# Conditioned transformer block: two gated FFNs, three-branch attention and retention

A Trainium2 kernel in Tile, and a series of changes to it. Each change is traced through the code, then its result is given.

The kernel runs 256 tokens of width 2048 through a gated feed-forward layer, a mixer of three-branch attention and retention, and a second feed-forward layer, each modulated from `c`. `run` walks the list `items`: weight pieces arrive by DMA in `raw` tiles, `prep` splits each one marked `"w"` into a high part on ScalarE and a low part on VectorE, and `unit` forms three matmuls per K tile and token half into `acc` banks (for one chunk `mx` banks) in PSUM. Pieces marked `"a"` are reduced on VectorE into `aacc` tiles and yield `mod` and `gt`. Follow-up work such as transposes and softmax steps waits in the queue `micro`, from which one entry is popped after each `"w"` piece. Tag slots and semaphore waits derived from the accesses to each tile order the engines.

## The inputs

The reference program's inputs, by name, type and shape:

~~~text
x: float32 [1, 256, 2048]
c: float32 [1, 2048]
w_ada: float32 [1, 2048, 18432]
b_ada: float32 [1, 18432]
g_norm: float32 [1, 3, 2048]
w_ffn_gate: float32 [1, 2, 2048, 5632]
w_ffn_up: float32 [1, 2, 2048, 5632]
w_ffn_down: float32 [1, 2, 5632, 2048]
w_in: float32 [1, 2048, 15408]
g_qk: float32 [1, 4, 128]
cmp_pos: float32 [1, 2, 32, 128]
cmp_w1: float32 [1, 2, 4096, 128]
cmp_b1: float32 [1, 2, 128]
cmp_w2: float32 [1, 2, 128, 128]
ret_gn_gain: float32 [1, 8, 256]
w_proj_nsa: float32 [1, 2048, 2048]
w_proj_ret: float32 [1, 2048, 2048]
w_out: float32 [1, 2048, 2048]
~~~

## The kernel

This version passes the check below.

~~~python
import math
from collections import deque
from contextlib import ExitStack
import numpy as np
import concourse.bass as bass
import concourse.tile as tile
from concourse import mybir
from concourse._compat import with_exitstack
F32 = mybir.dt.float32
F32R = mybir.dt.float32r
AF = mybir.ActivationFunctionType
ALU = mybir.AluOpType
AX = mybir.AxisListType
PSUM = bass.MemoryType.PSUM
P = 128
D = 2048
KT = D // P
S = 256
DFF = 5632
NCH = 512
EPS = 1e-6
TINY = float(np.finfo(np.float32).tiny)
HEADS, GROUPS, DH = 16, 4, 128
NCMP = (S - 32) // 16 + 1
RH, DK, DV = 8, 128, 256
O_KV, O_GL = 2048, 5120
O_QR, O_KR, O_VR, O_GR, O_GA, O_GB = 5168, 6192, 7216, 9264, 11312, 13360
RAW, PREP, AHEAD = 6, 3, 6
SLOPES = [2.0 ** (-8.0 * (i + 1) / HEADS) for i in range(HEADS)]
C_ID, C_D, C_BC, C_MC, C_END = 0, 128, 384, 384 + 2 * HEADS * NCMP, 384 + 2 * HEADS * NCMP + 2 * NCMP
def constants():
    k = np.zeros((P, C_END), np.float64)
    k[:, C_ID:C_ID + P] = np.eye(P)
    q, j = np.arange(P)[:, None], np.arange(S)[None, :]
    dist = P + q - j
    k[:, C_D:C_D + S] = np.where(dist >= 0, dist, 1e32)
    t = np.arange(S).reshape(2, P).T[:, :, None]
    start = 16 * np.arange(NCMP)[None, None, :]
    valid = start + 31 <= t
    sl = np.array(SLOPES)[None, None, :, None]
    bias = -sl * (t - (start + 15.5))[:, :, None, :]
    k[:, C_BC:C_MC] = np.where(valid[:, :, None, :], bias, -1e30).reshape(P, -1)
    k[:, C_MC:C_END] = valid.reshape(P, -1)
    lg = np.log1p(-np.exp2(-5.0 - np.arange(RH)))
    diff = np.arange(S)[None, :] - np.arange(P)[:, None]
    dec = np.where(diff[:, None, :] >= 0, np.exp(lg[None, :, None] * np.maximum(diff, 0)[:, None, :]), 0.0)
    return k.astype(np.float32), (dec * DK ** -0.5).astype(np.float32)
@with_exitstack
def block_kernel(ctx: ExitStack, tc: tile.TileContext, I, konst, decay, out):
    nc = tc.nc
    x_d = I["x"][0]
    ctx.enter_context(tc.manual_schedule())
    cp = ctx.enter_context(tc.tile_pool(name="cp", bufs=1))
    wp = ctx.enter_context(tc.tile_pool(name="wp", bufs=PREP))
    ap_ = ctx.enter_context(tc.tile_pool(name="ap", bufs=9))
    tp = ctx.enter_context(tc.tile_pool(name="tp", bufs=2))
    sp = ctx.enter_context(tc.tile_pool(name="sp", bufs=3))
    pp = ctx.enter_context(tc.tile_pool(name="pp", bufs=4, space=PSUM))
    def act_hi(dt=F32R):
        return ap_.tile([P, 4, S], dt, tag="ahi", name="ahi")
    def act_lo(dt=F32R):
        return ap_.tile([P, 4, S], dt, tag="alo", name="alo")
    def t4(shape=(P, 2, NCH)):
        return tp.tile(list(shape), F32, tag="t4", name="t4", bufs=8)
    def t2(shape=(P, NCH), dt=F32):
        return tp.tile(list(shape), dt, tag="t2", name="t2", bufs=6)
    def small(n, tag):
        return sp.tile([P, n], F32, tag=tag, name=tag)
    def mx(shape=(P, NCH)):
        return pp.tile(list(shape), F32, tag="mx", name="mx")
    def accb():
        return pp.tile([P, NCH], F32, tag="acc", name="accb")
    items, micro = [], deque()
    def weights(src, nk, n, fn):
        items.append(("w", src, nk, n, fn))
    def push(*fns):
        micro.extend(fns)
    def drain():
        while micro:
            f = micro.popleft()
            if f:
                f()
    def split(raw_ap, hi_ap, lo_ap):
        nc.scalar.activation(hi_ap, raw_ap, AF.Copy)
        nc.vector.tensor_tensor(lo_ap, raw_ap, hi_ap.bitcast(F32), op=ALU.subtract)
    def run():
        stream = [it for it in items if it[0] in "wa"]
        raws, split_, st = {}, {}, {"dma": 0, "prep": 0, "w": 0}
        def dma():
            i = st["dma"]
            _, src, nk, n, _ = stream[i]
            raw = wp.tile([P, 2 * NCH], F32, tag="raw", name="raw", bufs=RAW)
            raws[i] = raw
            dst = raw[:, :nk * n].rearrange("p (a n) -> p a n", a=nk)
            if len(src.shape) == 4:
                s = src.shape[2]
                dst = dst.rearrange("p a (s n) -> p a s n", s=s)
                for a in range(nk):
                    nc.sync.dma_start(dst[:, a], src[:, a])
            else:
                nc.sync.dma_start(dst, src)
            st["dma"] += 1
        def prep():
            i = st["prep"]
            kind, _, nk, n, fn = stream[i]
            raw = raws.pop(i)
            if kind == "w":
                hi = wp.tile([P, 2 * NCH], F32R, tag="whi", name="whi")
                lo = wp.tile([P, 2 * NCH], F32R, tag="wlo", name="wlo")
                split(raw[:, :nk * n], hi[:, :nk * n], lo[:, :nk * n])
                split_[i] = (hi[:, :nk * n].rearrange("p (a n) -> p a n", a=nk),
                             lo[:, :nk * n].rearrange("p (a n) -> p a n", a=nk))
                st["w"] += 1
            else:
                fn(raw[:, :nk * n].rearrange("p (a n) -> p a n", a=nk))
            st["prep"] += 1
            if st["dma"] < len(stream):
                dma()
        for _ in range(RAW):
            dma()
        at, nw = 0, 0
        for it in items:
            if it[0] == "do":
                it[1]()
                continue
            while st["prep"] < len(stream) and st["prep"] <= at + AHEAD:
                if stream[st["prep"]][0] == "w" and st["w"] >= nw + PREP:
                    break
                prep()
            if it[0] == "w":
                it[4](*split_.pop(at))
                nw += 1
                if micro:
                    f = micro.popleft()
                    if f:
                        f()
            at += 1
        drain()
    def rows(src, kt, nk, c0, n):
        return src[kt * P:(kt + nk) * P, c0:c0 + n].rearrange("(a p) n -> p a n", p=P)
    def unit(ps, act, kts, nk, n, K, hi, lo):
        for a in range(nk):
            kt = kts + a
            for t in range(2):
                xh, xl = act(kt, t)
                o = ps[t][:, :n]
                nc.tensor.matmul(o, xh, hi[:, a, :], start=kt == 0, stop=False)
                nc.tensor.matmul(o, xh, lo[:, a, :], start=False, stop=False)
                nc.tensor.matmul(o, xl, hi[:, a, :], start=False, stop=kt == K - 1)
    def chunk(act, src, K, n, done, nk=2, banks=accb):
        ps = []
        def step(kt):
            def f(hi, lo):
                if kt == 0:
                    for _ in range(2):
                        ps.append(banks())
                unit(ps, act, kt, nk, n, K, hi, lo)
                if kt + nk == K:
                    done(ps)
            return f
        return [("w", src(kt, nk), nk, n, step(kt)) for kt in range(0, K, nk)]
    def acts(his, los):
        def f(kt, t):
            return his[kt // 4][:, kt % 4, t * P:(t + 1) * P], los[kt // 4][:, kt % 4, t * P:(t + 1) * P]
        return f
    kc = cp.tile([P, C_END], F32, name="kc")
    nc.sync.dma_start(kc[:, C_ID:C_D], konst[:, C_ID:C_D])
    ident = kc[:, C_ID:C_ID + P]
    dist = kc[:, C_D:C_D + S]
    bias_c = kc[:, C_BC:C_MC].rearrange("p (t h c) -> p t h c", t=2, h=HEADS)
    mask_c = kc[:, C_MC:C_END].rearrange("p (t c) -> p t c", t=2)
    ones = cp.tile([P, P], F32, name="ones")
    nc.vector.memset(ones, 1.0)
    ones_r = cp.tile([P, P], F32R, name="ones_r")
    nc.scalar.activation(ones_r, ones, AF.Copy)
    mhalf = cp.tile([P, 8], F32, name="mhalf")
    nc.vector.memset(mhalf, -0.5)
    cols = cp.tile([P, 2 * P], F32, name="cols")
    cond = cp.tile([P, KT], F32, name="cond")
    x = cp.tile([P, 2, D], F32, name="x")
    w2 = cp.tile([P, 2, DH], F32, name="w2")
    r0 = t2([P, P])
    nc.sync.dma_start(r0[0:16], I["c"].rearrange("b (k p) -> (b k) p", p=P))
    ps0 = mx([P, P])
    nc.tensor.transpose(ps0[:, 0:16], r0[0:16], ident[0:16, 0:16])
    nc.scalar.activation(cond, ps0[:, 0:16], AF.Silu)
    def load_small():
        for t in range(2):
            nc.sync.dma_start(x[:, t], x_d[t * P:(t + 1) * P, :])
        r1 = t2([P, P])
        r2 = t2([P, P])
        nc.vector.memset(r1[0:32], 0.0)
        nc.sync.dma_start(r1[16:64], I["g_norm"][0].rearrange("i (k p) -> (i k) p", p=P))
        nc.sync.dma_start(r1[64:128], I["cmp_pos"][0].rearrange("i j p -> (i j) p"))
        b_rows = I["b_ada"].rearrange("b (i k p) -> (b i k) p", k=KT, p=P)
        nc.vector.memset(r2[96:128], 0.0)
        for i in range(3):
            nc.sync.dma_start(r2[32 * i:32 * i + 32], b_rows[48 * i:48 * i + 32])
        nc.sync.dma_start(r2[96:100], I["g_qk"][0])
        nc.sync.dma_start(r2[100:102], I["cmp_b1"][0])
        nc.sync.dma_start(r2[102:118], I["ret_gn_gain"][0].rearrange("h (a p) -> (h a) p", p=P))
        nc.sync.dma_start(kc[:, C_D:], konst[:, C_D:])
        nc.sync.dma_start(w2, I["cmp_w2"][0].rearrange("i e f -> e i f"))
        for i, r in enumerate((r1, r2)):
            ps = mx([P, P])
            nc.tensor.transpose(ps, r, ident)
            nc.vector.tensor_copy(cols[:, i * P:(i + 1) * P], ps)
        nc.vector.tensor_scalar(gq, g_qk[:, 0:1], DH ** -0.5, None, op0=ALU.mult)
    g_norm = cols[:, 16:64].rearrange("p (i k) -> p i k", i=3)
    pos = cols[:, 64:128].rearrange("p (i j) -> p i j", i=2)
    b_col = cols[:, 128:224].rearrange("p (i k) -> p i k", i=6)
    g_qk = cols[:, 224:228]
    b1 = cols[:, 228:230]
    gain = cols[:, 230:246]
    gq = cp.tile([P, 1], F32, name="gq")
    mod = cp.tile([P, 2, KT], F32, name="mod")
    gates = cp.tile([P, 2, 48], F32, name="gates")
    ss = cp.tile([P, 2, 4], F32, name="ss")
    gt = cp.tile([P, D], F32, name="gt")
    def rsqrt_mean(o, ssq, n):
        w = o.shape[-1]
        nc.gpsimd.tensor_scalar(o, ssq, 1.0 / n, EPS, op0=ALU.mult, op1=ALU.add)
        nc.gpsimd.tensor_tensor(o, o, mhalf[:, :w], op=ALU.pow)
    def ada(i, n, done):
        box = []
        def step(kt):
            def f(raw):
                if kt == 0:
                    box.append(cp.tile([P, NCH], F32, tag="aacc", name="aacc", bufs=2))
                for a in range(2):
                    k = cond[:, kt + a:kt + a + 1]
                    if kt + a == 0:
                        nc.vector.tensor_scalar(box[0], raw[:, a], k, None, op0=ALU.mult)
                    else:
                        nc.vector.scalar_tensor_tensor(box[0], raw[:, a], k, box[0], op0=ALU.mult, op1=ALU.add)
            return f
        its = [("a", rows(I["w_ada"][0], kt, 2, i * D + n * NCH, NCH), 2, NCH, step(kt)) for kt in range(0, KT, 2)]
        return its + [("do", lambda: done(box[0]))]
    def ada_cols(i, n):
        lay, scale = divmod(i, 3)
        def done(acc):
            ps = over_partitions(acc)
            o4 = small(4, "o4")
            junk = t2([P, P])
            for k in range(4):
                nc.vector.scalar_tensor_tensor(junk, ps[:, k * P:(k + 1) * P], 1.0, ident, op0=ALU.mult, op1=ALU.mult,
                                               accum_out=o4[:, k:k + 1])
            o = mod[:, scale, 4 * n:4 * n + 4]
            nc.vector.tensor_tensor(o, o4, b_col[:, 2 * lay + scale, 4 * n:4 * n + 4], op=ALU.add)
            if scale:
                nc.vector.scalar_tensor_tensor(o, o, 1.0, g_norm[:, lay, 4 * n:4 * n + 4], op0=ALU.add, op1=ALU.mult)
        return ada(i, n, done)
    def over_partitions(acc):
        hi = t2(dt=F32R)
        lo = t2(dt=F32R)
        split(acc, hi, lo)
        ps = mx()
        nc.tensor.matmul(ps, ones_r, hi, start=True, stop=False)
        nc.tensor.matmul(ps, ones_r, lo, start=False, stop=True)
        return ps
    def ada_gate(i, n, factor):
        br = []
        def load():
            br.append(t2([P, NCH]))
            c0 = i * D + n * NCH
            nc.sync.dma_start(br[0][0:1, :], I["b_ada"][0:1, c0:c0 + NCH])
        def done(acc):
            nc.vector.tensor_tensor(acc[0:1], acc[0:1], br[0][0:1], op=ALU.add)
            ps = over_partitions(acc)
            nc.scalar.activation(gt[:, n * NCH:(n + 1) * NCH], ps, AF.Copy, scale=factor)
        return [("do", load)] + ada(i, n, done)
    def interleave(main, fill, units):
        o, k, w = [], 0, 0
        nf = sum(f[0] == "a" for f in fill)
        given = 0
        for it in main:
            o.append(it)
            if it[0] == "w":
                w += 1
                while k < len(fill) and (given < nf * w / units or fill[k][0] == "do"):
                    given += fill[k][0] == "a"
                    o.append(fill[k])
                    k += 1
        return o + fill[k:]
    def square(t, n):
        j = t2()
        nc.scalar.activation(j, x[:, t, n * NCH:(n + 1) * NCH], AF.Square, accum_out=ss[:, t, n:n + 1])
    def rstd_x():
        r = small(2, "rx")
        nc.vector.tensor_reduce(r, ss, axis=AX.X, op=ALU.add)
        rsqrt_mean(r, r, D)
        return r
    def to_banks(src):
        banks = []
        for b in range(2):
            ps = mx([P, 2, S])
            for a in range(2):
                for t in range(2):
                    nc.tensor.transpose(ps[:, a, t * P:(t + 1) * P], src(t, 2 * b + a), ident)
            banks.append(ps)
        return banks
    def x_scaled(n):
        o = t4([P, 4, S])
        banks = to_banks(lambda t, k: x[:, t, n * NCH + k * P:n * NCH + (k + 1) * P])
        for k in range(4):
            nc.vector.tensor_scalar(o[:, k], banks[k // 2][:, k % 2], mod[:, 1, 4 * n + k:4 * n + k + 1], None, op0=ALU.mult)
        return o
    def rstd_rows():
        r = rstd_x()
        dg = t2([P, 2, P])
        for t in range(2):
            nc.vector.tensor_scalar(dg[:, t], ident, r[:, t:t + 1], None, op0=ALU.mult)
        ps = mx([P, 2, S])
        nc.tensor.matmul(ps[:, 0], ones, dg.rearrange("p t s -> p (t s)"), start=True, stop=True)
        return ps[:, 0]
    def norm(xa, his, los):
        xa.append(x_scaled(3))
        r = rstd_rows()
        for n in range(4):
            h = xa[n]
            for b in range(2):
                hb = h[:, 2 * b:2 * b + 2]
                nc.vector.tensor_tensor(hb, hb, r[:, None, :].to_broadcast([P, 2, S]), op=ALU.mult)
            his.append(act_hi())
            los.append(act_lo())
            for k in range(4):
                b = mod[:, 0, 4 * n + k:4 * n + k + 1]
                nc.scalar.activation(his[n][:, k], h[:, k], AF.Identity, bias=b)
                nc.vector.scalar_tensor_tensor(los[n][:, k], h[:, k], b, his[n][:, k].bitcast(F32), op0=ALU.add, op1=ALU.subtract)
    def split_banks(banks, hi, lo, scale=None):
        for b, ps in enumerate(banks):
            h = hi[:, 2 * b:2 * b + 2]
            nc.scalar.activation(h, ps, AF.Copy)
            nc.vector.tensor_tensor(lo[:, 2 * b:2 * b + 2], ps, h.bitcast(F32), op=ALU.subtract)
    def add_x(ps, n, last):
        for t in range(2):
            y = t2()
            nc.vector.tensor_tensor(y, ps[t], gt[:, n * NCH:(n + 1) * NCH], op=ALU.mult)
            xs = x[:, t, n * NCH:(n + 1) * NCH]
            (nc.vector if last and n == 3 else nc.gpsimd).tensor_tensor(xs, xs, y, op=ALU.add)
            if last:
                last(t, n)
    def ffn(l, his, los, last, first=None):
        act = acts(his, los)
        wg, wu, wd = (I[k][0, l] for k in ("w_ffn_gate", "w_ffn_up", "w_ffn_down"))
        sg, shi, slo = {}, {}, {}
        def src(w, c):
            return lambda kt, nk: rows(w, kt, nk, c * NCH, NCH)
        def gate_done(c):
            def f(ps):
                sg[c] = t4()
                for t in range(2):
                    nc.scalar.activation(sg[c][:, t], ps[t], AF.Silu)
            return f
        def up_done(c):
            def f(ps):
                g = sg.pop(c)
                for t in range(2):
                    nc.vector.tensor_tensor(g[:, t], ps[t], g[:, t], op=ALU.mult)
                def tr():
                    shi[c] = act_hi()
                    slo[c] = act_lo()
                    banks = to_banks(lambda t, k: g[:, t, k * P:(k + 1) * P])
                    split_banks(banks, shi[c], slo[c])
                push(None, tr)
            return f
        its = []
        groups = ((0, 1, 2, 3), (4, 5, 6, 7), (8, 9, 10))
        if first:
            g0 = chunk(act, src(wg, 0), KT, NCH, gate_done(0))
            u0 = chunk(act, src(wu, 0), KT, NCH, up_done(0))
            g1 = chunk(act, src(wg, 1), KT, NCH, gate_done(1), banks=mx)
            its += first(0)
            for j in range(4):
                w = [it for q in (g0, u0, g1) for it in q[2 * j:2 * j + 2]]
                its += interleave(w, first(j + 1), 6) if j < 3 else w
        for gi, group in enumerate(groups):
            for c in group:
                if not (first and c < 2):
                    its += chunk(act, src(wg, c), KT, NCH, gate_done(c))
                if not (first and c < 1):
                    its += chunk(act, src(wu, c), KT, NCH, up_done(c))
            for n in range(4):
                def dact(kt, t, group=group):
                    c = group[kt // 4]
                    return (shi[c][:, kt % 4, t * P:(t + 1) * P], slo[c][:, kt % 4, t * P:(t + 1) * P])
                def ddone(ps, n=n, fin=last if gi == 2 else None):
                    add_x(ps, n, fin)
                k0 = group[0] * 4
                its += chunk(dact, lambda kt, nk, k0=k0, n=n: rows(wd, k0 + kt, nk, n * NCH, NCH),
                             4 * len(group), NCH, ddone)
        return its
    xT = cp.tile([P, KT, S], F32, tag="big", name="xT")
    def x_normed():
        load_small()
        for t in range(2):
            for n in range(4):
                square(t, n)
        r = rstd_x()
        for n in range(4):
            xs = t4()
            for t in range(2):
                nc.vector.tensor_scalar(xs[:, t], x[:, t, n * NCH:(n + 1) * NCH], r[:, t:t + 1], None, op0=ALU.mult)
            banks = to_banks(lambda t, k: xs[:, t, k * P:(k + 1) * P])
            for b in range(2):
                nc.scalar.activation(xT[:, 4 * n + 2 * b:4 * n + 2 * b + 2], banks[b], AF.Copy)
    h1, l1 = [], []
    def first(j):
        def mk():
            h32 = t4([P, 4, S])
            for k in range(4):
                kt = 4 * j + k
                nc.vector.tensor_scalar(h32[:, k], xT[:, kt], mod[:, 1, kt:kt + 1], mod[:, 0, kt:kt + 1],
                                        op0=ALU.mult, op1=ALU.add)
            h1.append(act_hi())
            l1.append(act_lo())
            split(h32, h1[j], l1[j])
        o = ada_cols(1, j) + ada_cols(0, j) + [("do", mk)]
        if j == 0:
            o.insert(3, ("do", x_normed))
        return o
    def squared(xa):
        def f(t, n):
            square(t, n)
            if t == 1 and n < 3:
                push(None, lambda: xa.append(x_scaled(n)))
        return f
    xa2, xa3 = [], []
    f1 = ffn(0, h1, l1, squared(xa2), first)
    head, w = [], 0
    while w < 24:
        head.append(f1.pop(0))
        w += head[-1][0] == "w"
    items.extend(head)
    fill = [it for n in range(4) for it in ada_gate(2, n, 0.5)]
    items.extend(interleave(f1[:40], fill, 40))
    fill = [it for i in (3, 4) for n in range(4) for it in ada_cols(i, n)]
    items.extend(interleave(f1[40:], fill, len(f1) - 44))
    u_hi, u_lo = [], []
    w1 = [[], []]
    for i in range(2):
        def ld(i=i):
            for b in range(4):
                w = act_hi(F32) if i == 0 else act_lo(F32)
                w = w.rearrange("p a s -> p (a s)").rearrange("p (j e) -> p j e", e=DH)
                nc.sync.dma_start(w, I["cmp_w1"][0, i, b * 8 * P:(b + 1) * 8 * P, :].rearrange("(j p) e -> p j e", p=P))
                w1[i].append(w)
        at = len(items) - 10 - 8 * i
        items.insert(at, ("do", ld))
    items.append(("do", lambda: (drain(), norm(xa2, u_hi, u_lo))))
    u = acts(u_hi, u_lo)
    win = I["w_in"][0]
    mix = []
    def in_chunk(c0, n, done, nk=2):
        return chunk(u, lambda kt, k: rows(win, kt, k, c0, n), KT, n, done, nk)
    def seg_chunk(c0, width, s, g, n, done):
        def src(kt, nk):
            v = win[kt * P:(kt + nk) * P, c0:c0 + width * s].rearrange("(a p) (s w) -> p a s w", p=P, s=s)
            return v[:, :, :, g * n:(g + 1) * n]
        return chunk(u, src, KT, s * n, done)
    def evac(ps, func=AF.Copy):
        o = t4()
        for t in range(2):
            nc.scalar.activation(o[:, t], ps[t], func)
        return o
    kcT = cp.tile([P, GROUPS * NCMP], F32, name="kcT")
    vc = cp.tile([P, GROUPS, DH], F32, name="vc")
    def compress(i):
        def done(ps):
            z = evac(ps)
            box = {}
            def tr():
                zT = t4([P, 4, S])
                banks = to_banks(lambda t, k: z[:, t, k * P:(k + 1) * P])
                for b in range(2):
                    nc.vector.tensor_copy(zT[:, 2 * b:2 * b + 2], banks[b])
                zp = []
                for h in range(2):
                    zz = t4([P, GROUPS, NCMP, 16])
                    src = bass.AP(tensor=zT.tensor, offset=zT.offset + 16 * h,
                                  ap=[list(zT.ap[0]), [S, GROUPS], [16, NCMP], [1, 16]])
                    pb = pos[:, i, 16 * h:16 * h + 16][:, None, None, :].to_broadcast([P, GROUPS, NCMP, 16])
                    nc.vector.tensor_tensor(zz, src, pb, op=ALU.add)
                    zp.append(zz)
                box["zp"] = zp
            def first_layer(b):
                def f():
                    if b == 0:
                        box["ps"] = mx()
                    for jj in range(8):
                        j = 8 * b + jj
                        nc.tensor.matmul(box["ps"][:, :60], w1[i][b][:, jj, :],
                                         box["zp"][j // 16][:, :, :, j % 16], start=j == 0, stop=j == 31)
                    if b == 3:
                        g = small(60, "g60")
                        nc.scalar.activation(g, box["ps"][:, :60], AF.Gelu_apprx_tanh, bias=b1[:, i:i + 1])
                        box["g"] = g
                return f
            def second_layer():
                g = box["g"]
                ps2 = mx()
                if i == 1:
                    for k in range(GROUPS):
                        nc.tensor.matmul(ps2[0:NCMP, k * DH:(k + 1) * DH], g[:, k * NCMP:(k + 1) * NCMP],
                                         w2[:, 1, :], start=True, stop=True)
                    nc.vector.tensor_copy(vc[0:NCMP], ps2[0:NCMP, :].rearrange("p (g d) -> p g d", g=GROUPS))
                    return
                nc.tensor.matmul(ps2[0:60, :DH], g, w2[:, 0, :], start=True, stop=True)
                kn = t2([P, DH])
                junk = t2([P, DH])
                sc = small(1, "s1")
                nc.vector.tensor_copy(kn[0:60], ps2[0:60, :DH])
                nc.vector.scalar_tensor_tensor(junk[0:60], kn[0:60], 1.0, kn[0:60], op0=ALU.mult, op1=ALU.mult,
                                               accum_out=sc[0:60])
                nc.gpsimd.tensor_scalar(sc[0:60], sc[0:60], 1.0 / DH, EPS, op0=ALU.mult, op1=ALU.add)
                nc.gpsimd.tensor_tensor(sc[0:60], sc[0:60], mhalf[0:60, 0:1], op=ALU.pow)
                nc.vector.tensor_scalar(kn[0:60], kn[0:60], sc[0:60], None, op0=ALU.mult)
                box["kn"] = kn
            def to_kcT():
                ps3 = mx()
                nc.tensor.transpose(ps3[:, :60], box["kn"][0:60, :], ident[0:60, 0:60])
                nc.vector.tensor_scalar(kcT, ps3[:, :60], g_qk[:, 1:2], None, op0=ALU.mult)
            push(tr, None, *[first_layer(b) for b in range(4)], None, second_layer)
            if i == 0:
                push(None, to_kcT)
        return done
    def gate_logits(hi, lo):
        ps = mx([P, 2, S])
        o = ps[0:48, 0]
        for kt in range(KT):
            xh, xl = u_hi[kt // 4][:, kt % 4], u_lo[kt // 4][:, kt % 4]
            nc.tensor.matmul(o, hi[:, kt], xh, start=kt == 0, stop=False)
            nc.tensor.matmul(o, hi[:, kt], xl, start=False, stop=False)
            nc.tensor.matmul(o, lo[:, kt], xh, start=False, stop=kt == KT - 1)
        gT = t2([P, S])
        nc.scalar.activation(gT[0:48], o, AF.Sigmoid)
        def tr():
            ps = mx()
            for t in range(2):
                nc.tensor.transpose(ps[:, 48 * t:48 * t + 48], gT[0:48, t * P:(t + 1) * P], ident[0:48, 0:48])
            nc.vector.tensor_copy(gates, ps[:, :96].rearrange("p (t c) -> p t c", t=2))
        push(tr)
    mix += in_chunk(O_KV, NCH, compress(0))
    mix += in_chunk(O_KV + NCH, NCH, compress(1))
    mix.append(("w", rows(win, 0, KT, O_GL, 48), KT, 48, gate_logits))
    o_hi, o_lo = [], []
    def normed(src, n):
        sc = small(8, "s8")
        junk = t2([P, DH])
        for i, s in enumerate(src):
            nc.vector.scalar_tensor_tensor(junk, s, 1.0, s, op0=ALU.mult, op1=ALU.mult, accum_out=sc[:, i:i + 1])
        rsqrt_mean(sc[:, :n], sc[:, :n], DH)
        return sc
    def attention(g):
        box = {}
        B3 = [P, 4, DH]
        def kv_done(ps):
            kv = evac(ps)
            box["kv"] = kv
            for t in range(2):
                ks = [kv[:, t, s * DH:(s + 1) * DH] for s in (0, 2)]
                sc = normed(ks, 2)
                for i, k in enumerate(ks):
                    nc.gpsimd.tensor_scalar(k, k, sc[:, i:i + 1], None, op0=ALU.mult)
        def q_done(ps):
            q = evac(ps)
            sc = normed([q[:, t, h * DH:(h + 1) * DH] for t in range(2) for h in range(4)], 8)
            qv = q.rearrange("p t (h d) -> p (t h) d", h=4)
            nc.gpsimd.tensor_tensor(qv, qv, sc[:, :8, None].to_broadcast([P, 8, DH]), op=ALU.mult)
            box["q"] = q
            push(*steps)
        def k_tr():
            kv = box["kv"]
            kT = t2([P, 2, S])
            ps = mx([P, 2, S])
            for i in range(2):
                for t in range(2):
                    nc.tensor.transpose(ps[:, i, t * P:(t + 1) * P], kv[:, t, 2 * i * DH:(2 * i + 1) * DH], ident)
            for i in range(2):
                nc.scalar.activation(kT[:, i], ps[:, i], AF.Copy, scale=g_qk[:, 2 + i:3 + i])
            box["kT"] = kT
        def q_tr():
            qT = t4([P, 4, S])
            banks = to_banks(lambda t, k: box["q"][:, t, k * DH:(k + 1) * DH])
            for b in range(2):
                nc.vector.tensor_scalar(qT[:, 2 * b:2 * b + 2], banks[b], gq, None, op0=ALU.mult)
            box["qT"] = qT
        def weigh(p, sums, gate, n):
            nc.gpsimd.tensor_scalar(sums, sums, TINY, None, op0=ALU.max)
            nc.vector.reciprocal(sums, sums)
            nc.gpsimd.tensor_tensor(sums, sums, gate, op=ALU.mult)
        def c_scores():
            qT = box["qT"]
            ps = mx()
            for t in range(2):
                for h in range(4):
                    c0 = (t * 4 + h) * NCMP
                    nc.tensor.matmul(ps[:, c0:c0 + NCMP], qT[:, h, t * P:(t + 1) * P],
                                     kcT[:, g * NCMP:(g + 1) * NCMP], start=True, stop=True)
            n = 8 * NCMP
            pc = small(n, "pc")
            pv = pc.rearrange("p (t h c) -> p t h c", t=2, h=4)
            p3 = pc.rearrange("p (a c) -> p a c", c=NCMP)
            nc.vector.tensor_tensor(pv, ps[:, :n].rearrange("p (t h c) -> p t h c", t=2, h=4),
                                    bias_c[:, :, 4 * g:4 * g + 4, :], op=ALU.add)
            m = small(8, "m8")
            nc.vector.tensor_reduce(m, p3, axis=AX.X, op=ALU.max)
            nc.vector.tensor_tensor(p3, p3, m[:, :, None].to_broadcast([P, 8, NCMP]), op=ALU.subtract)
            nc.scalar.activation(pc, pc, AF.Exp)
            for t in range(2):
                nc.gpsimd.tensor_tensor(pv[:, t], pv[:, t], mask_c[:, t, None, :].to_broadcast([P, 4, NCMP]), op=ALU.mult)
            s8 = small(8, "s8")
            nc.vector.tensor_reduce(s8, p3, axis=AX.X, op=ALU.add)
            sv = s8.rearrange("p (t h) -> p t h", t=2)
            weigh(p3, sv, gates[:, :, 4 * g:4 * g + 4], 8)
            nc.gpsimd.tensor_tensor(p3, p3, s8[:, :, None].to_broadcast([P, 8, NCMP]), op=ALU.mult)
            box["pc"] = pc
        def c_tr():
            pT = t4([P, 2, NCH])
            for t in range(2):
                ps = mx()
                for h in range(4):
                    c0 = (t * 4 + h) * NCMP
                    nc.tensor.transpose(ps[0:NCMP, h * P:(h + 1) * P], box["pc"][:, c0:c0 + NCMP], ident)
                nc.scalar.activation(pT[0:NCMP, t], ps[0:NCMP], AF.Copy)
            box["pcT"] = pT
        def scores(br, t):
            def f():
                n = P * (t + 1)
                qT, kT = box["qT"], box["kT"]
                s = t4([P, 4, S]) if t else t2([P, 4, P])
                d = dist if t else dist[:, P:]
                per = NCH // n
                for b in range(4 // per):
                    ps = mx([P, per, n])
                    for a in range(per):
                        h = b * per + a
                        nc.tensor.matmul(ps[:, a], qT[:, h, t * P:(t + 1) * P], kT[:, br, :n], start=True, stop=True)
                    for a in range(per):
                        h = b * per + a
                        nc.vector.scalar_tensor_tensor(s[:, h], d, -SLOPES[4 * g + h], ps[:, a],
                                                       op0=ALU.mult, op1=ALU.add)
                m = small(4, "m4")
                sums = small(4, "s4")
                nc.vector.tensor_reduce(m, s, axis=AX.X, op=ALU.max, negate=True)
                for h in range(4):
                    nc.scalar.activation(s[:, h], s[:, h], AF.Exp, bias=m[:, h:h + 1], accum_out=sums[:, h:h + 1])
                c0 = 16 * (1 + br) + 4 * g
                weigh(s, sums, gates[:, t, c0:c0 + 4], 4)
                nc.gpsimd.tensor_tensor(s, s, sums[:, :, None].to_broadcast([P, 4, n]), op=ALU.mult)
                box["p", br, t] = s
            return f
        def p_tr(br, t):
            def f():
                s = box["p", br, t]
                for j in range(t + 1):
                    ps = mx([P, 4, P])
                    for h in range(4):
                        nc.tensor.transpose(ps[:, h], s[:, h, j * P:(j + 1) * P], ident)
                    pT = t2([P, 4, P])
                    if j:
                        nc.vector.tensor_copy(pT, ps)
                    else:
                        nc.scalar.activation(pT, ps, AF.Copy)
                    box["pT", br, t, j] = pT
            return f
        def pv(t, brs, cmp_):
            def f():
                start = ("o", t) not in box
                if start:
                    box["o", t] = mx()
                ps = box["o", t]
                for br in brs:
                    for j in range(t + 1):
                        nc.tensor.matmul(ps, box["kv"][:, j, (2 * br + 1) * DH:(2 * br + 2) * DH],
                                         box["pT", br, t, j].rearrange("p h q -> p (h q)"), start=start, stop=False)
                        start = False
                if cmp_:
                    nc.tensor.matmul(ps, vc[0:NCMP, g, :], box["pcT"][0:NCMP, t], start=False, stop=True)
                    if t:
                        o_hi.append(act_hi())
                        o_lo.append(act_lo())
                    hi = o_hi[g][:, :, t * P:(t + 1) * P]
                    lo = o_lo[g][:, :, t * P:(t + 1) * P]
                    pq = ps.rearrange("p (h q) -> p h q", h=4)
                    nc.scalar.activation(hi, pq, AF.Copy)
                    nc.vector.tensor_tensor(lo, pq, hi.bitcast(F32), op=ALU.subtract)
            return f
        steps = [k_tr, q_tr, c_scores, scores(1, 1), scores(0, 1), c_tr, p_tr(1, 1),
                 lambda: (pv(1, (1,), False)(), p_tr(0, 1)()), scores(1, 0), pv(1, (0,), True), scores(0, 0),
                 p_tr(1, 0), p_tr(0, 0), pv(0, (1, 0), True)]
        return (seg_chunk(O_KV + 1024, NCH, 4, g, DH, kv_done)
                + in_chunk(g * NCH, NCH, q_done))
    for g in range(GROUPS):
        mix += attention(g)
    r_hi, r_lo = [], []
    def retention(qd):
        box = {}
        def qk_done(ps):
            qk = evac(ps)
            dec = t2([P, 2, S])
            nc.sync.dma_start(dec, decay[:, 2 * qd:2 * qd + 2, :])
            box["dec"] = dec
            def tr():
                qkT = t4([P, 4, S])
                banks = to_banks(lambda t, k: qk[:, t, k * P:(k + 1) * P])
                for b in range(2):
                    nc.vector.tensor_copy(qkT[:, 2 * b:2 * b + 2], banks[b])
                box["qkT"] = qkT
            push(None, tr, None, scores(0), scores(1))
        def v_done(ps):
            box["v"] = evac(ps)
        def g_done(ps):
            box["g"] = evac(ps, AF.Silu)
            push(None, y(0), y(1), None, y_tr(0), y_tr(1))
        def scores(h):
            def f():
                qkT, dec = box["qkT"], box["dec"]
                ps = mx()
                nc.tensor.matmul(ps[:, :S], qkT[:, 2 + h, :P], qkT[:, h, :], start=True, stop=True)
                nc.tensor.matmul(ps[:, S:S + P], qkT[:, 2 + h, P:], qkT[:, h, P:], start=True, stop=True)
                sT = t2([P, S + P])
                nc.vector.tensor_tensor(sT[:, :S], ps[:, :S], dec[:, h, :], op=ALU.mult)
                nc.vector.tensor_tensor(sT[:, S:], ps[:, S:S + P], dec[:, h, :P], op=ALU.mult)
                box["s", h] = sT
            return f
        def y(h):
            def f():
                sT, v, G = box["s", h], box["v"], box["g"]
                vh = slice(h * DV, (h + 1) * DV)
                ps = mx([P, 2, DV])
                nc.tensor.matmul(ps[:, 0], sT[:, :P], v[:, 0, vh], start=True, stop=True)
                nc.tensor.matmul(ps[:, 1], sT[:, P:S], v[:, 0, vh], start=True, stop=False)
                nc.tensor.matmul(ps[:, 1], sT[:, S:], v[:, 1, vh], start=False, stop=True)
                st = sp.tile([P, 2, 6], F32, name="bst")
                mv = sp.tile([P, 2, 2], F32, name="bmv")
                rs = small(2, "rs")
                for t in range(2):
                    nc.vector.bn_stats(st[:, t], ps[:, t])
                    nc.vector.bn_aggr(mv[:, t], st[:, t])
                nc.gpsimd.tensor_scalar(rs, mv[:, :, 1], EPS, None, op0=ALU.add)
                nc.gpsimd.tensor_tensor(rs, rs, mhalf[:, :2], op=ALU.pow)
                yn = t2([P, 2, DV])
                for t in range(2):
                    nc.vector.tensor_scalar(yn[:, t], ps[:, t], mv[:, t, 0:1], rs[:, t:t + 1],
                                            op0=ALU.subtract, op1=ALU.mult)
                nc.gpsimd.tensor_tensor(yn, yn, G[:, :, vh], op=ALU.mult)
                box["y", h] = yn
            return f
        def y_tr(h):
            def f():
                yn = box["y", h]
                if h == 0:
                    r_hi.append(act_hi())
                    r_lo.append(act_lo())
                ps = mx([P, 2, S])
                for a in range(2):
                    for t in range(2):
                        nc.tensor.transpose(ps[:, a, t * P:(t + 1) * P], yn[:, t, a * P:(a + 1) * P], ident)
                for a in range(2):
                    kt = 4 * qd + 2 * h + a
                    gc = gain[:, kt:kt + 1]
                    hi, lo = r_hi[qd][:, 2 * h + a], r_lo[qd][:, 2 * h + a]
                    nc.scalar.activation(hi, ps[:, a], AF.Copy, scale=gc)
                    nc.vector.scalar_tensor_tensor(lo, ps[:, a], gc, hi.bitcast(F32), op0=ALU.mult, op1=ALU.subtract)
            return f
        return (seg_chunk(O_QR, 1024, 2, qd, 256, qk_done)
                + in_chunk(O_VR + qd * NCH, NCH, v_done)
                + in_chunk(O_GR + qd * NCH, NCH, g_done))
    mix += retention(0)
    A = []
    def proj(w, act, n, done):
        return chunk(act, lambda kt, nk: rows(w, kt, nk, n * NCH, NCH), KT, NCH, done)
    def a_done(n):
        def f(ps):
            if not A:
                A.append(cp.tile([P, 2, D], F32, tag="big", name="A"))
            for t in range(2):
                nc.scalar.activation(A[0][:, t, n * NCH:(n + 1) * NCH], ps[t], AF.Copy)
        return f
    def ga_done(n):
        def f(ps):
            g = evac(ps, AF.Sigmoid)
            a = A[0][:, :, n * NCH:(n + 1) * NCH]
            nc.gpsimd.tensor_tensor(a, a, g, op=ALU.mult)
        return f
    m_hi, m_lo, sgb = [], [], {}
    def gb_done(n):
        def f(ps):
            sgb[n] = evac(ps, AF.Sigmoid)
        return f
    def merge(n):
        def f():
            m_hi.append(act_hi())
            m_lo.append(act_lo())
            banks = to_banks(lambda t, k: A[0][:, t, n * NCH + k * P:n * NCH + (k + 1) * P])
            split_banks(banks, m_hi[n], m_lo[n])
        return f
    def b_done(n):
        def f(ps):
            g = sgb.pop(n)
            a = A[0][:, :, n * NCH:(n + 1) * NCH]
            for t in range(2):
                nc.vector.tensor_tensor(g[:, t], ps[t], g[:, t], op=ALU.mult)
            nc.gpsimd.tensor_tensor(a, a, g, op=ALU.add)
            if n == 0:
                push(None, None, merge(0))
        return f
    for n in range(4):
        mix += proj(I["w_proj_nsa"][0], acts(o_hi, o_lo), n, a_done(n))
    mix += retention(1) + retention(2) + retention(3)
    for n in range(4):
        mix += in_chunk(O_GA + n * NCH, NCH, ga_done(n))
    for n in range(4):
        mix += in_chunk(O_GB + n * NCH, NCH, gb_done(n))
        if n == 3:
            mix.append(("do", lambda: push(merge(1), None, merge(2))))
        mix += proj(I["w_proj_ret"][0], acts(r_hi, r_lo), n, b_done(n))
    mix.append(("do", lambda: push(merge(3))))
    for n in range(4):
        mix += proj(I["w_out"][0], acts(m_hi, m_lo), n, lambda ps, n=n: add_x(ps, n, squared(xa3)))
    fill = [it for n in range(4) for it in ada_gate(5, n, 1.0)]
    fill += [it for i in (6, 7) for n in range(4) for it in ada_cols(i, n)]
    items.extend(interleave(mix, fill, 250))
    h3, l3 = [], []
    items.append(("do", lambda: (drain(), norm(xa3, h3, l3))))
    def store(t, n):
        nc.sync.dma_start(out[0, t * P:(t + 1) * P, n * NCH:(n + 1) * NCH], x[:, t, n * NCH:(n + 1) * NCH])
    f3 = ffn(1, h3, l3, store)
    fill = [it for n in range(4) for it in ada_gate(8, n, 0.5)]
    items.extend(interleave(f3, fill, 50))
    run()
_INS = ["x", "c", "w_ada", "b_ada", "g_norm", "w_ffn_gate", "w_ffn_up", "w_ffn_down", "w_in", "g_qk", "cmp_pos",
        "cmp_w1", "cmp_b1", "cmp_w2", "ret_gn_gain", "w_proj_nsa", "w_proj_ret", "w_out"]
def kernel(**inputs):
    import concourse.bacc as bacc
    from concourse.bass_utils import run_bass_kernel_spmd
    nc = bacc.Bacc("TRN2", target_bir_lowering=False, num_devices=1, dynamic_dma_scratch_size=1024)
    arrays, aps = {}, {}
    for name in _INS:
        a = np.ascontiguousarray(inputs[name])
        arrays[f"in_{name}_dram"] = a
        aps[name] = nc.dram_tensor(f"in_{name}_dram", a.shape, mybir.dt.from_np(a.dtype), kind="ExternalInput").ap()
    consts = []
    for name, a in zip(("const_dram", "decay_dram"), constants()):
        arrays[name] = a
        consts.append(nc.dram_tensor(name, a.shape, F32, kind="ExternalInput").ap())
    out = nc.dram_tensor("out_0_dram", (1, S, D), F32, kind="ExternalOutput").ap()
    with tile.TileContext(nc) as tc:
        block_kernel(tc, aps, *consts, out)
    r = run_bass_kernel_spmd(nc, [arrays], core_ids=[0])
    return r.results[0]["out_0_dram"]
~~~

## The check

Each version is built for the chip and then run in the instruction-level simulator with its race detector on. The run must end, and the outputs must be finite and agree with the reference within bounds. A version can fail by a data race (a PSUM bank conflict among them), a semaphore race, a deadlock, NaN or inf, wrong values, a read of memory that it has not written, or a refusal by the build. The simulator fills memory that was never written with NaN and refuses most reads of bytes that still belong to an earlier tile. Tile gives a tile its slot at its first write; tiles of one tag take their slots in the order in which the code first writes them, while other ready work may be reordered; a deadlock over slots is found when the kernel is built.

## Change 1, to the kernel above

~~~diff
--- before.py
+++ after.py
@@ -25,7 +25,7 @@
 RH, DK, DV = 8, 128, 256
 O_KV, O_GL = 2048, 5120
 O_QR, O_KR, O_VR, O_GR, O_GA, O_GB = 5168, 6192, 7216, 9264, 11312, 13360
-RAW, PREP, AHEAD = 6, 3, 6
+RAW, PREP, AHEAD = 8, 3, 6
 SLOPES = [2.0 ** (-8.0 * (i + 1) / HEADS) for i in range(HEADS)]
 C_ID, C_D, C_BC, C_MC, C_END = 0, 128, 384, 384 + 2 * HEADS * NCMP, 384 + 2 * HEADS * NCMP + 2 * NCMP
 def constants():
@@ -52,7 +52,7 @@
     ctx.enter_context(tc.manual_schedule())
     cp = ctx.enter_context(tc.tile_pool(name="cp", bufs=1))
     wp = ctx.enter_context(tc.tile_pool(name="wp", bufs=PREP))
-    ap_ = ctx.enter_context(tc.tile_pool(name="ap", bufs=9))
+    ap_ = ctx.enter_context(tc.tile_pool(name="ap", bufs=8))
     tp = ctx.enter_context(tc.tile_pool(name="tp", bufs=2))
     sp = ctx.enter_context(tc.tile_pool(name="sp", bufs=3))
     pp = ctx.enter_context(tc.tile_pool(name="pp", bufs=4, space=PSUM))
~~~

The change raises `RAW` from 6 to 8, so eight `raw` weight loads may be in flight, and cuts the `ap` pool from nine to eight buffers for each of `ahi` and `alo`. Two things are to be checked: whether the `raw`, `ahi` and `alo` slots together fit in SBUF, and whether eight `ahi` and `alo` slots suffice when `y_tr` first writes `r_hi[0]` and `r_lo[0]`.

A `raw` tile is `[P, 2 * NCH]` in fp32, 4 KiB per partition, and an `ahi` or `alo` tile, `[P, 4, S]`, is 4 KiB too. Eight `raw` and sixteen activation slots take 32 + 64 KiB; six and eighteen took 24 + 72. The sum stays 96 KiB, so the fit holds.

`norm` writes four `u_hi` tiles, read until the last `gb_done` chunk. Attention writes `o_hi[0]` to `o_hi[3]`, read by all four `w_proj_nsa` chunks. These eight fill `ahi`. `g_done` of `retention(0)` pushes six entries, so `y_tr(0)` is popped after the fourth `w_proj_nsa` piece, and its `nc.scalar.activation(hi, ps[:, a], AF.Copy, scale=gc)` needs a ninth slot.

With `PREP` at 3, pieces beyond the sixth are unsplit. The seventh's `nc.scalar.activation(hi_ap, raw_ap, AF.Copy)` stands behind the blocked write, since `tc.manual_schedule()` keeps ScalarE's instructions in the order written. TensorE then lacks weights for the last reads of `o_hi`, no `ahi` slot comes free, and unread `raw` tiles block further loads. The circle is closed.

Verdict: it deadlocks.

Result: the version deadlocked.

~~~text
DeadlockException: Deadlock detected!
Tile ahi_9927 (needed by I-9934, InstActivation from kernel.py::764) is waiting for a slot of tag 'ahi' (without tag= or offset=, a tile's tag is its name) of pool 'ap' (bufs=8); all of that tag's slots are held by ahi_6434, ahi_6446, ahi_6458, ahi_6470, ahi_7737, ahi_8301, ahi_8873, ahi_9428.
Tile raw_9942 (needed by I-9943, InstDMACopy from kernel.py::101) is waiting for a slot of tag 'raw' (without tag= or offset=, a tile's tag is its name) of pool 'wp' (bufs=8); all of that tag's slots are held by raw_9776, raw_9794, raw_9798, raw_9819, raw_9856, raw_9891, raw_9895, raw_9913.
If the tiles on a line above must be live at the same time, raise bufs= for their tag or give some of them another tag.
  line 849, in kernel: with tile.TileContext(nc) as tc:
~~~

## Change 2, to the kernel above

~~~diff
--- before.py
+++ after.py
@@ -123,7 +123,7 @@
             if it[0] == "do":
                 it[1]()
                 continue
-            while st["prep"] < len(stream) and st["prep"] <= at + AHEAD:
+            while st["prep"] < len(stream) and (st["prep"] <= at or st["w"] < nw + PREP):
                 if stream[st["prep"]][0] == "w" and st["w"] >= nw + PREP:
                     break
                 prep()
@@ -164,7 +164,7 @@
             return his[kt // 4][:, kt % 4, t * P:(t + 1) * P], los[kt // 4][:, kt % 4, t * P:(t + 1) * P]
         return f
     kc = cp.tile([P, C_END], F32, name="kc")
-    nc.sync.dma_start(kc[:, C_ID:C_D], konst[:, C_ID:C_D])
+    nc.sync.dma_start(kc, konst)
     ident = kc[:, C_ID:C_ID + P]
     dist = kc[:, C_D:C_D + S]
     bias_c = kc[:, C_BC:C_MC].rearrange("p (t h c) -> p t h c", t=2, h=HEADS)
~~~

The change replaces the `AHEAD` limit on `prep` with a rule that continues until `PREP` weight pieces are ready, and loads all of `kc` in the first DMA. Two things are to be checked: whether `prep` never first-writes an `aacc` tile whose slot depends on a `done` issued later, and whether the second load of `kc[:, C_D:]` in `load_small` is ordered against every access of those columns.

`items` opens with `first(0)`: eight `"a"` pieces for `ada_cols(1, 0)`, eight for `ada_cols(0, 0)`, each set closed by a `"do"` that runs `done`. One `"w"` piece follows, then pieces of `ada_cols(1, 1)`. At the first item `at`, `nw` and `st["w"]` are 0, so `prep` runs on until three `"w"` pieces are split, before any `"do"`. Positions 0 and 8 fill both `aacc` slots; position 17 first-writes a third tile.

A slot comes free once `split` in the first `done` has read `box[0]`. That `split` is issued later, and its `nc.vector.tensor_tensor` stands behind the blocked `nc.vector.tensor_scalar` on VectorE, since `tc.manual_schedule()` keeps VectorE's instructions in the order written. Position 17's `raw` stays unread, positions 17 to 22 hold all six `raw` slots, and the load for position 23 waits as well.

Both `kc` loads write columns `C_D:` of one tracked tile, so the second waits for the first; `ident` lies outside `C_D:`, and `dist`, `bias_c` and `mask_c` are read in later attention steps. The `aacc` circle alone deadlocks.

Verdict: it deadlocks.

Result: the version deadlocked.

~~~text
DeadlockException: Deadlock detected!
Tile aacc_184 (needed by I-185, InstTensorScalarPtr from kernel.py::233) is waiting for a slot of tag 'aacc' (without tag= or offset=, a tile's tag is its name) of pool 'cp' (bufs=2); all of that tag's slots are held by aacc_112, aacc_145.
Tile raw_187 (needed by I-188, InstDMACopy from kernel.py::101) is waiting for a slot of tag 'raw' (without tag= or offset=, a tile's tag is its name) of pool 'wp' (bufs=6); all of that tag's slots are held by raw_160, raw_164, raw_168, raw_172, raw_176, raw_182.
If the tiles on a line above must be live at the same time, raise bufs= for their tag or give some of them another tag.
  line 849, in kernel: with tile.TileContext(nc) as tc:
~~~

## Change 3, to the kernel above

~~~diff
--- before.py
+++ after.py
@@ -75,6 +75,8 @@
         items.append(("w", src, nk, n, fn))
     def push(*fns):
         micro.extend(fns)
+    def soon(*fns):
+        micro.extendleft(reversed(fns))
     def drain():
         while micro:
             f = micro.popleft()
@@ -236,10 +238,13 @@
             return f
         its = [("a", rows(I["w_ada"][0], kt, 2, i * D + n * NCH, NCH), 2, NCH, step(kt)) for kt in range(0, KT, 2)]
         return its + [("do", lambda: done(box[0]))]
-    def ada_cols(i, n):
+    def ada_cols(i, n, later=True):
         lay, scale = divmod(i, 3)
         def done(acc):
-            ps = over_partitions(acc)
+            hi, lo = in_parts(acc)
+            f = lambda: columns(over_partitions(hi, lo))
+            soon(None, None, f) if later else f()
+        def columns(ps):
             o4 = small(4, "o4")
             junk = t2([P, P])
             for k in range(4):
@@ -250,10 +255,12 @@
             if scale:
                 nc.vector.scalar_tensor_tensor(o, o, 1.0, g_norm[:, lay, 4 * n:4 * n + 4], op0=ALU.add, op1=ALU.mult)
         return ada(i, n, done)
-    def over_partitions(acc):
+    def in_parts(acc):
         hi = t2(dt=F32R)
         lo = t2(dt=F32R)
         split(acc, hi, lo)
+        return hi, lo
+    def over_partitions(hi, lo):
         ps = mx()
         nc.tensor.matmul(ps, ones_r, hi, start=True, stop=False)
         nc.tensor.matmul(ps, ones_r, lo, start=False, stop=True)
@@ -266,8 +273,9 @@
             nc.sync.dma_start(br[0][0:1, :], I["b_ada"][0:1, c0:c0 + NCH])
         def done(acc):
             nc.vector.tensor_tensor(acc[0:1], acc[0:1], br[0][0:1], op=ALU.add)
-            ps = over_partitions(acc)
-            nc.scalar.activation(gt[:, n * NCH:(n + 1) * NCH], ps, AF.Copy, scale=factor)
+            hi, lo = in_parts(acc)
+            soon(None, None, lambda: nc.scalar.activation(gt[:, n * NCH:(n + 1) * NCH], over_partitions(hi, lo),
+                                                          AF.Copy, scale=factor))
         return [("do", load)] + ada(i, n, done)
     def interleave(main, fill, units):
         o, k, w = [], 0, 0
@@ -415,7 +423,7 @@
             h1.append(act_hi())
             l1.append(act_lo())
             split(h32, h1[j], l1[j])
-        o = ada_cols(1, j) + ada_cols(0, j) + [("do", mk)]
+        o = ada_cols(1, j, False) + ada_cols(0, j, False) + [("do", mk)]
         if j == 0:
             o.insert(3, ("do", x_normed))
         return o
~~~

The change splits `over_partitions` in two and, outside `first`, defers its matmuls and their consumers to the front of `micro` through `soon`. Two things are to be checked: whether the six `t2` slots suffice while `hi` and `lo` stay live across the intervening steps, and whether every deferred or displaced step runs before the first read of its result, such as `mod`, `gt`, `shi` or `o_hi`.

Deferred work sits at the front of `micro` as `None, None, f`, so `hi` and `lo` live for three weight pieces; the `done` items that defer lie at least ten pieces apart. The tightest place follows piece 40 of `mix`: `t2` holds `kT`, two `pT`, `hi`, `lo` and the next `br`, six of six. At piece 41 `kv_done` writes `junk`, a seventh, on VectorE. `hi` and `lo` are read by TensorE matmuls after piece 43, and with `PREP` at 3 pieces 41 to 43 were split before piece 41 ran. TensorE gets there without `junk`, and two slots come free.

In `first`, `mk` reads `mod` immediately, and `False` makes `f()` run at once. The last `gt` part of `ada_gate(2, 3)` is written after the second `w_ffn_down` piece and read after the 32nd. The displaced `tr` makes `shi[3]` after the fourth; `dact` takes it at the seventh. Attention's last step follows piece 97 of `mix`; `o_hi` is first read at 106. `ada_cols(4, 2)` finishes eleven pieces before `x_scaled(0)`, and `drain()` precedes each `norm`.

Verdict: it passes the check.

Result: the version passed the check.
